# A change to a kernel

A Trainium2 kernel in raw Bass. Each change is traced through the code before it is run; then its result is given, and at the end why.

## The inputs

From the reference program:

~~~python
D_MODEL = 1024
BATCH = 1
SEQ = 256
DEPTH = 1
N_MIXERS = 4
MIX_WIDTH = D_MODEL // 4
HEAD_DIM = 64
N_HEADS = MIX_WIDTH // HEAD_DIM
CHUNK = 64
ROPE_THETA = 10000.0
NORM_EPS = 1e-6
NEG_INF = -1e30
CONV_W = 4
NSA_KV_GROUPS = 2
NSA_HPG = N_HEADS // NSA_KV_GROUPS
KV_WIDTH = NSA_KV_GROUPS * HEAD_DIM
CMP_LEN = 32
CMP_STRIDE = 16
SEL_BLOCK = 64
SEL_TOPK = 16
WINDOW = 512
WIN_QBLOCK = 128
SEL_QBLOCK = 32
FORCE_BONUS = 1e3
PEER_HEADS = 8
PEER_NKEYS = 128
PEER_EXPERTS = PEER_NKEYS * PEER_NKEYS
PEER_QDIM = 256
PEER_TOPK = 16
PEER_TCHUNK = 128
IN_WIDTHS = (
    MIX_WIDTH, MIX_WIDTH, MIX_WIDTH, MIX_WIDTH,
    MIX_WIDTH, MIX_WIDTH, MIX_WIDTH, N_HEADS, N_HEADS, MIX_WIDTH,
    MIX_WIDTH, KV_WIDTH, KV_WIDTH, KV_WIDTH, KV_WIDTH, KV_WIDTH, KV_WIDTH, 3 * N_HEADS,
    MIX_WIDTH, MIX_WIDTH, MIX_WIDTH, MIX_WIDTH,
)
IN_OFFSETS = tuple(int(v) for v in np.cumsum(IN_WIDTHS)[:-1])
N_IN = sum(IN_WIDTHS)
~~~

The reference program's inputs, by name, type and shape:

~~~text
x: float32 [1, 256, 1024]
norm1_g: float32 [1, 1024]
w_in: float32 [1, 1024, 4116]
hgrn_lb: float32 [1, 256]
hgrn_onorm_g: float32 [1, 256]
mlstm_conv_w: float32 [1, 4, 512]
mlstm_conv_b: float32 [1, 512]
mlstm_gate_b: float32 [1, 8]
mlstm_onorm_g: float32 [1, 256]
nsa_qnorm_g: float32 [1, 64]
nsa_knorm_g: float32 [1, 3, 64]
nsa_cmp_pe: float32 [1, 2, 32, 64]
nsa_cmp_w: float32 [1, 2, 2048, 64]
ret_onorm_g: float32 [1, 256]
w_up: float32 [1, 4, 256, 1024]
w_gate: float32 [1, 4, 1024, 1024]
w_out: float32 [1, 1024, 1024]
norm2_g: float32 [1, 1024]
peer_wq: float32 [1, 1024, 2048]
peer_keys: float32 [1, 8, 2, 128, 128]
peer_u: float32 [1, 16384, 1024]
peer_v: float32 [1, 16384, 1024]
~~~

## The kernel

This version passes the check below. Parts that the changes do not touch are left out, as marked.

~~~python
from contextlib import ExitStack
import concourse.bass as bass
from concourse import mybir
F32 = mybir.dt.float32
BF16 = mybir.dt.bfloat16
U32 = mybir.dt.uint32
ALU = mybir.AluOpType
ACT = mybir.ActivationFunctionType
AX = mybir.AxisListType.X
P = 128
T = 256
NT = T // P
D = 1024
KD = D // P
H = 4
HD = 64
NCMP = 15
CMPL = 32
CMPS = 16
PH = 8
PK = 16
NK = 128
EPS = 1e-6
NEG = -1e30
GONE = -3e38
SCALE = HD ** -0.5
SLOT = 4096
WSLOTS = 3
GROUP = 2
NG = NK // GROUP
URING = 4
TB = 4
WIDTHS = dict(hq=256, hf=256, hi=256, hg=256, mq=256, mk=256, mv=256, mi=4, mf=4, mo=256, nq=256,
              kc=128, vc=128, ks=128, vs=128, kw=128, vw=128, ng=12, rq=256, rk=256, rv=256, rg=256)
PROJ = [("hf", "hq"), ("rq", "rk"), ("nq", "ks", "kw"), ("mq", "mk"), ("kc", "vc", "mi", "mf", "ng"),
        ("rv", "hi"), ("vs", "vw", "mv"), ("hg", "mo"), ("rg",)]
RET, HG, ML, NSA = 3, 0, 1, 2
ORDER = [RET, HG, ML, NSA]
CONST_LATE = dict(ident=128, iota=128, iota16=16)
CONST_FRONT = dict(cos=64, sin=64, mneg=128, c01=384, retd=1536, reset=256, ones=256, cmpneg=32,
                   cmp01=32, sel=512, level=1024)
PARAMS = dict(g1=8, cw=16, cb=4, pe=64, gb=2, gh=256, gm=256, gr=256, gqk=512, gkc=128)
N_PROJ = 18
N_GATE = 16
SLOT_LAST = [1, 3, 5, 7, 10, 12, 14, 16, 17]
LEVELS = [0, 1, 2, 4, 8, 16, 32, 64, 128]
TR = {n: i for i, n in enumerate(
    ["rq", "rk", "qrot", "q", "ks", "kw", "mlgate", "mlden", "kcmp", "pc0", "pc1",
     "s0", "s1a", "s1b", "o3", "o0", "o1", "w0", "w1a", "w1b", "o2", "i", "g"])}
AV = {n: i for i, n in enumerate(["hg", "ret", "ml", "cmp", "sel", "win"])}
def offsets(table):
    out, at = {}, 0
    for name, n in table.items():
        out[name] = (at, n)
        at += n
    return out, at
def bcast(ap, n):
    return ap.unsqueeze(ap.ndim).to_broadcast([*ap.shape, n])
def repeat(ap, n, axis=1):
    shape = [*ap.shape]
    shape.insert(axis, n)
    return ap.unsqueeze(axis).to_broadcast(shape)
def build(nc, x, w_in, w_cmp, w_gate, w_up, w_out, wq, keys, u_tab, v_tab, g2, late, front, params, out):
# ... lines 64 to 66 left out
    with ExitStack() as ctx:
        def sem(name):
            return ctx.enter_context(nc.semaphore(name))
        TOP = 53200
        arena = ctx.enter_context(nc.sbuf_tensor("arena", [P, TOP], F32))
        ps = ctx.enter_context(nc.psum_tensor("ps", [P, 8, 512], F32))
        class Region:
            def __init__(self, start, end):
                self.at, self.end = start, end
            def take(self, n):
                a = self.at
                self.at += n
                assert self.at <= self.end, (self.at, self.end)
                return arena[:, a:a + n]
        hbuf = arena[:, 0:NK * T].rearrange("p (j t) -> p j t", t=T)
        peer = Region(NK * T, TOP)
        uring = peer.take(URING * GROUP * D).rearrange("p (s j n) -> p s j n", s=URING, j=GROUP)
        whi = peer.take(GROUP * D).bitcast(BF16).rearrange("p (s j n) -> p s j n", s=2, j=GROUP)
        wlo = peer.take(GROUP * D).bitcast(BF16).rearrange("p (s j n) -> p s j n", s=2, j=GROUP)
        xhi = peer.take(D).bitcast(BF16).rearrange("p (k t) -> p k t", k=KD)
        xlo = peer.take(D).bitcast(BF16).rearrange("p (k t) -> p k t", k=KD)
        ahi = peer.take(GROUP * T).bitcast(BF16).rearrange("p (s j t) -> p s j t", s=2, j=GROUP)
        alo = peer.take(GROUP * T).bitcast(BF16).rearrange("p (s j t) -> p s j t", s=2, j=GROUP)
        i1T, i2T, ghT, glT = (peer.take(T) for _ in range(4))
        iota_bf = peer.take(64).bitcast(BF16)
        oh1h, oh1l, oh2 = (peer.take(TB * NK).bitcast(BF16).rearrange("p (s t n) -> p s t n", s=2, t=TB)
                           for _ in range(3))
        top = peer.at
        xres = peer.take(NT * D).rearrange("p (a n) -> p a n", a=NT)
        late_sb = peer.take(n_late)
        g2_sb = peer.take(KD)
        rt = Region(16384, 32768)
        qT = arena[:, 12288:16384].rearrange("p (c t) -> p c t", t=T)
# ... lines 100 to 133 left out
        small = fr.take(512)
        def const(name):
            o, n = (off_late if name in off_late else off_front)[name]
            return (late_sb if name in off_late else front_sb)[:, o:o + n]
        def par(name):
            o, n = off_par[name]
            return par_sb[:, o:o + n]
# ... lines 141 to 180 left out
        def head_norm(o):
            return o.rearrange("p (g n) -> p g n", n=HD)
        def scored(ap4):
            return ps[:, 2:6, 0:384]
        x_loaded, consts_loaded, stored = sem("x_loaded"), sem("consts_loaded"), sem("stored")
        w_loaded = [sem(f"w_loaded{i}") for i in range(WSLOTS)]
        u_loaded = [sem(f"u_loaded{i}") for i in range(URING)]
# ... lines 188 to 213 left out
        xhi_ready, xlo_ready = sem("xhi_ready"), sem("xlo_ready")
        q_full, q_done, s_full, s_done = sem("q_full"), sem("q_done"), sem("s_full"), sem("s_done")
        vals_ready, g_exp, routed = sem("vals_ready"), sem("g_exp"), sem("routed")
        hi_ready, ulo_ready, vlo_ready = sem("hi_ready"), sem("ulo_ready"), sem("vlo_ready")
        ahi_ready, alo_ready = sem("ahi_ready"), sem("alo_ready")
        group_full, gelu_done = sem("group_full"), sem("gelu_done")
        oh_ready, g_full, g_taken, y2_full, y2_ready = (sem("oh_ready"), sem("g_full"), sem("g_taken"),
                                                        sem("y2_full"), sem("y2_ready"))
        stream = [(w_in[i], SLOT, (proj_full, SLOT_LAST[i] + 1)) for i in range(len(PROJ))]
        stream += [(w_cmp, SLOT, (cmp_full, 1))]
        CMP_SLOT = len(stream) - 1
        GATE_SLOT = len(stream)
        stream += [(w_gate[i], SLOT, (proj_full, N_PROJ + 2 * (i + 1))) for i in range(8)]
        UP_SLOT = len(stream)
        stream += [(w_up[i], SLOT, (up_full, 8 * (i + 1))) for i in range(2)]
        OUT_SLOT = len(stream)
        stream += [(w_out[i], SLOT, (y_full, 2 * (i + 1))) for i in range(2)]
        WQ_SLOT = len(stream)
        stream += [(wq[i], SLOT, (q_full, 2 * (i + 1))) for i in range(4)]
        KEY_SLOT = len(stream)
        stream += [(keys, 16 * NK, None)]
        def wait_slot(eng, n):
            eng.wait_ge(w_loaded[n % WSLOTS], 16 * (n // WSLOTS + 1))
        block = ctx.enter_context(nc.Block())
        @block.sync
        def _(sp):
            sp.dma_start(xres, x).then_inc(x_loaded, 16)
            for dst, src in ((late_sb, late), (front_sb, front), (par_sb, params), (g2_sb, g2)):
                sp.dma_start(dst, src).then_inc(consts_loaded, 16)
            for n, (src, size, _free) in enumerate(stream):
                if n >= WSLOTS:
                    free, value = stream[n - WSLOTS][2]
                    sp.wait_ge(free, value)
                elif n == 2:
                    sp.wait_ge(xt_full, 1)
                sp.dma_start(wslot(n)[:, 0:size], src).then_inc(w_loaded[n % WSLOTS], 16)
                if n == WQ_SLOT:
                    sp.wait_ge(up_add, 12)
                    sp.wait_ge(up_mul, 16)
                    for s in range(URING):
                        sp.dma_start(uring[:, s], u_tab[s].rearrange("p (j n) -> p j n", j=GROUP)
                                     ).then_inc(u_loaded[s], 16)
            for a in range(NT):
                sp.wait_ge(y2_ready, a + 1)
                sp.dma_start(out[a * P:(a + 1) * P, :], xres[:, a, :]).then_inc(stored, 16)
            sp.wait_ge(stored, 16 * NT)
        @block.tensor
        def _(pe):
            mm, tp = nc.tensor.matmul, nc.tensor.transpose
            def turn_x(src, ready_at):
                pe.wait_ge(xs_ready, ready_at)
                for k in range(KD):
                    for a in range(NT):
                        last = tp(ps[:, 2 + k // 2, (k % 2) * T + a * P:(k % 2) * T + (a + 1) * P],
                                  src[:, a, k * P:(k + 1) * P], ident)
                last.then_inc(xt_full, 1)
            def feature_tiles(bank, w, cols, rhs=xnT, width=P):
                for i, c in enumerate(cols):
                    for k in range(KD):
                        last = mm(ps[0:width, bank, i * T:(i + 1) * T], w[:, k, c:c + width], rhs[:, k, :],
                                  start=(k == 0), stop=(k == KD - 1))
                return last
            def token_tile(bank, col, w, a, c0, n, src=xnT):
                for k in range(KD):
                    last = mm(ps[:, bank, col:col + n], src[:, k, a * P:(a + 1) * P], w[:, k, c0:c0 + n],
                              start=(k == 0), stop=(k == KD - 1))
                return last
# ... lines 281 to 302 left out
            def gate(i):
                u = N_PROJ + i
                wait_slot(pe, GATE_SLOT + i // 2)
                pe.wait_ge(proj_done, u - 1)
                w = wslot(GATE_SLOT + i // 2).rearrange("p (k n) -> p k n", k=KD)
                c = (i % 2) * 256
                feature_tiles(u % 2, w, (c, c + P)).then_inc(proj_full, 1)
            def hg_level(li):
# ... lines 311 to 332 left out
                last.then_inc(hg_full, 1)
            def av(name, weights, values, blocks=None):
                n = AV[name]
                if n >= 1:
                    pe.wait_ge(av_taken, n)
                for a in range(NT):
                    for h in range(H):
                        parts = range(a + 1)
                        for s in parts:
                            last = mm(ps[:, 7, a * 256 + h * HD:a * 256 + (h + 1) * HD], weights(a, s, h),
                                      values(s, h), start=(s == 0), stop=(s == a))
                last.then_inc(av_full, 1)
            def tri(buf):
                return lambda a, s, h: buf[:, h, (a + s) * P:(a + s + 1) * P]
            def tr_begin(name):
                if TR[name]:
                    pe.wait_ge(tr_taken, TR[name])
            def turn_heads(name, src):
                tr_begin(name)
                for f in range(2):
                    for a in range(NT):
                        last = tp(ps[:, 6, f * T + a * P:f * T + (a + 1) * P], src(f, a), ident)
                last.then_inc(tr_full, 1)
            def full_scores(q, k, full):
                for h in range(H):
                    f, r = h // 2, slice(64 * (h % 2), 64 * (h % 2) + 64)
                    mm(ps[:, 2 + h, 0:T], k[r, f, 0:P], q[r, f, :], start=True, stop=True)
                    last = mm(ps[:, 2 + h, T:T + P], k[r, f, P:T], q[r, f, P:T], start=True, stop=True)
                last.then_inc(full, 1)
            def att_scores(n, which, a):
                b = 2 + 2 * (n % 2)
                if n >= 2:
                    pe.wait_ge(att_max, n - 1)
                for h in range(H):
                    f, r = h // 2, slice(64 * (h % 2), 64 * (h % 2) + 64)
                    w = (a + 1) * P
                    last = mm(ps[:, b + h % 2, f * T:f * T + w], attT[r, 2, f, a * P:(a + 1) * P],
                              attT[r, 4 + which, f, 0:w], start=True, stop=True)
                last.then_inc(att_full, 1)
            def att_turn(n, a, names):
                pe.wait_ge(att_exp, n + 1)
                p = att_s[n % 2].rearrange("p (h n) -> p h n", h=H)
                for s, name in enumerate(names):
                    tr_begin(name)
                    for h in range(H):
                        last = tp(ps[:, 6, h * P:(h + 1) * P], p[:, h, s * P:(s + 1) * P], ident)
                    last.then_inc(tr_full, 1)
# ... lines 380 to 392 left out
            def turn_out(name, m, ready_at):
                pe.wait_ge(o_ready, ready_at)
                turn_heads(name, lambda f, a: obuf[:, m, a * 256 + f * P:a * 256 + (f + 1) * P])
# ... lines 396 to 563 left out
            for u in range(8):
# ... lines 565 to 567 left out
                for c in range(4):
                    last = mm(ps[:, 2 + c4, c * NK:(c + 1) * NK], qT[:, 4 * c4 + c, a * P:(a + 1) * P],
                              kk[:, 4 * c4 + c, :], start=True, stop=True)
                last.then_inc(s_full, 1)
            pe.wait_ge(xhi_ready, 1)
            pe.wait_ge(xlo_ready, 1)
            def u_group(s, hi_at, lo_at, gelu_at):
                pe.wait_ge(hi_ready, hi_at)
                pe.wait_ge(ulo_ready, lo_at)
                if gelu_at is not None:
                    pe.wait_ge(gelu_done, gelu_at)
                for j in range(GROUP):
                    for k in range(KD):
                        o = ps[:, s % 2, j * T:(j + 1) * T]
                        h_, l_ = whi[:, s % 2, j, k * P:(k + 1) * P], wlo[:, s % 2, j, k * P:(k + 1) * P]
                        mm(o, h_, xhi[:, k, :], start=(k == 0), stop=False)
                        mm(o, h_, xlo[:, k, :], start=False, stop=False)
                        last = mm(o, l_, xhi[:, k, :], start=False, stop=(k == KD - 1))
                last.then_inc(group_full, 1)
            for s in range(4):
                u_group(s, s + 1, s + 1, s - 1 if s >= 2 else None)
            with pe.Fori(1, NG // 8) as i:
                for s in range(4):
                    g = i * 4 + s
                    u_group(s, g + 1, g + 1, g - 1)
            pe.wait_ge(routed, 1)
            tr_begin("i")
            for w in range(2):
# ... lines 596 to 601 left out
            last.then_inc(tr_full, 1)
            with pe.Fori(NG // 8, NG // 4) as i:
                for s in range(4):
                    g = i * 4 + s
                    u_group(s, g + 1, g + 1, g - 1)
            with pe.Fori(0, T // TB // 2) as i:
                for s in range(2):
                    pe.wait_ge(oh_ready, i * 2 + s + 1)
                    for t in range(TB):
                        o = ps[:, 6 + s, t * NK:(t + 1) * NK]
                        mm(o, oh1h[:, s, t, :], oh2[:, s, t, :], start=True, stop=False)
                        last = mm(o, oh1l[:, s, t, :], oh2[:, s, t, :], start=False, stop=True)
                    last.then_inc(g_full, 1)
            def v_group(s, g, first=False, final=False):
                pe.wait_ge(hi_ready, g + NG + 1)
                pe.wait_ge(vlo_ready, g + 1)
                pe.wait_ge(ahi_ready, g + 1)
                pe.wait_ge(alo_ready, g + 1)
                b = s % 2
                for j in range(GROUP):
                    for a in range(NT):
                        ah, al = ahi[:, b, j, a * P:(a + 1) * P], alo[:, b, j, a * P:(a + 1) * P]
                        st, en = first and j == 0, final and j == GROUP - 1
                        for c in range(2):
                            o = ps[:, 2 + 2 * a + c, :]
                            mm(o, ah, whi[:, b, j, c * 512:(c + 1) * 512], start=st, stop=False)
                            mm(o, ah, wlo[:, b, j, c * 512:(c + 1) * 512], start=False, stop=False)
                            last = mm(o, al, whi[:, b, j, c * 512:(c + 1) * 512], start=False, stop=en)
                last.then_inc(group_full, 1)
            pe.wait_ge(s_done, 8)
            for s in range(4):
                v_group(s, s, first=(s == 0))
            with pe.Fori(1, NG // 4 - 1) as i:
                for s in range(4):
                    v_group(s, i * 4 + s)
            for s in range(4):
                v_group(s, NG - 4 + s, final=(s == 3))
        @block.scalar
        def _(act):
            act_fn = nc.scalar.activation
            count = [0]
            def link(ins):
                count[0] += 1
                ins.then_inc(act_done, 1)
                act.wait_ge(act_done, count[0])
            def signal(ins, s, value):
                ins.then_inc(s, 1)
                act.wait_ge(s, value)
            def evacuate(u):
# ... lines 651 to 672 left out
            def gate(i):
                u = N_PROJ + i
                act.wait_ge(proj_full, u + 1)
                m, k = ORDER[i // 4], 2 * (i % 4)
                signal(act_fn(gates[:, m, k:k + 2, :].rearrange("p k t -> p (k t)"), ps[:, u % 2, :],
                              ACT.Sigmoid), proj_done, u + 1)
            def hg_exp(li):
# ... lines 680 to 684 left out
                L = LEVELS[li]
# ... lines 686 to 704 left out
                signal(last, hg_e_ready, li)
            def take_turned(name, dst, src=None, fn=ACT.Copy):
                act.wait_ge(tr_full, TR[name] + 1)
                signal(act_fn(dst, ps[:, 6, :] if src is None else src, fn), tr_taken, TR[name] + 1)
            def root(ready, at, dst, src, s):
                act.wait_ge(ready, at)
                signal(act_fn(dst, src, ACT.Sqrt), s, at)
            root(rms_ready, 1, small[:, 4:6], small[:, 2:4], root_ready)
# ... lines 713 to 771 left out
            def att_exps(n, a):
                act.wait_ge(att_max, n + 1)
                w = (a + 1) * P
                p = att_s[n % 2].rearrange("p (h n) -> p h n", h=H)
                for h in range(H):
                    last = act_fn(p[:, h, 0:w], p[:, h, 0:w], ACT.Exp, bias=nmx[:, n % 2, h:h + 1], scale=SCALE,
                                  accum_out=zsum[:, 1 + n // 2, a * H + h:a * H + h + 1])
                signal(last, att_exp, n + 1)
            def att_take(n, names):
                for s, name in enumerate(names):
                    take_turned(name, att_p[n % 2][:, s * 512:(s + 1) * 512])
# ... lines 783 to 792 left out
            def take_out(name, m):
                take_turned(name, outsT[:, m].rearrange("p f t -> p (f t)"))
# ... lines 795 to 808 left out
                   xhi_ready, 1)
            def high(s, at):
                act.wait_ge(u_loaded[s % 4], at)
                return act_fn(whi[:, s % 2].rearrange("p j n -> p (j n)"),
                              uring[:, s % 4].rearrange("p j n -> p (j n)"), ACT.Copy)
            high(0, 16).then_inc(hi_ready, 1)
            high(1, 16).then_inc(hi_ready, 1)
            for u in range(8):
                act.wait_ge(q_full, u + 1)
                act_fn(qT[:, 2 * u:2 * u + 2, :].rearrange("p c t -> p (c t)"), ps[:, u % 2, :], ACT.Copy
                       ).then_inc(q_done, 1)
            for u in range(8):
                act.wait_ge(s_full, u + 1)
                act_fn(s_sb[:, u // 4, 4 * (u % 4):4 * (u % 4) + 4, :].rearrange("p c n -> p (c n)"),
                       ps[:, 2 + u % 4, :], ACT.Copy).then_inc(s_done, 1)
            def reload(table, load, s):
                act.dma_start(uring[:, s], table[bass.ds(load, 1)].rearrange("o p (j n) -> p (o j) n", j=GROUP)
                              ).then_inc(u_loaded[s], 16)
            def u_step(i, s, table=u_tab, skip=0):
                g = i * 4 + s
                act.wait_ge(group_full, g + 1)
                reload(table, g + URING - skip, s)
                high(s + 2, i * 16 + (16 if s < 2 else 32)).then_inc(hi_ready, 1)
                act_fn(hbuf[:, bass.ds(g * GROUP, GROUP), :].rearrange("p j t -> p (j t)"), ps[:, s % 2, :],
                       ACT.Gelu).then_inc(gelu_done, 1)
            with act.Fori(0, NG // 8) as i:
                for s in range(4):
                    u_step(i, s)
            act.wait_ge(vals_ready, 1)
            signal(act_fn(vals.rearrange("p a c k -> p (a c k)"), vals.rearrange("p a c k -> p (a c k)"),
                          ACT.Exp), g_exp, 1)
            act.wait_ge(tr_taken, TR["g"] + 1)
            with act.Fori(NG // 8, NG // 4 - 1) as i:
                for s in range(4):
                    u_step(i, s)
            for s in range(4):
                u_step(NG // 4 - 1, s, v_tab, NG)
            def a_high(s, g):
                return act_fn(ahi[:, s % 2].rearrange("p j t -> p (j t)"),
                              hbuf[:, bass.ds(g * GROUP, GROUP), :].rearrange("p j t -> p (j t)"), ACT.Copy)
            act.wait_ge(g_taken, T // TB)
            a_high(0, 0).then_inc(ahi_ready, 1)
            a_high(1, 1).then_inc(ahi_ready, 1)
            def v_step(i, s, last=False):
                g = i * 4 + s
                act.wait_ge(group_full, g + NG + 1)
                if not last:
                    reload(v_tab, g + URING, s)
                high(s + 2, i * 16 + NG * 4 + (16 if s < 2 else 32)).then_inc(hi_ready, 1)
                a_high(s, g + 2).then_inc(ahi_ready, 1)
            with act.Fori(0, NG // 4 - 1) as i:
                for s in range(4):
                    v_step(i, s)
            v_step(NG // 4 - 1, 0, last=True)
            v_step(NG // 4 - 1, 1, last=True)
        @block.vector
        def _(dve):
            v = nc.vector
            count = [0]
            def link(ins):
                count[0] += 1
                ins.then_inc(dve_done, 1)
                dve.wait_ge(dve_done, count[0])
            def signal(ins, s, value):
                ins.then_inc(s, 1)
                dve.wait_ge(s, value)
            def rms(n, xs, st, g, dst):
# ... lines 876 to 890 left out
            def mean_squares(dst, src, n):
                link(v.tensor_reduce(dst, src, AX, ALU.add))
                return v.tensor_scalar(dst, dst, 1.0 / HD, EPS, ALU.mult, ALU.add)
# ... lines 894 to 905 left out
            def hg_diff(li):
                if li >= 3:
                    dve.wait_ge(hg_e_ready, li - 2)
                L = LEVELS[li]
# ... lines 910 to 919 left out
            def hg_query(li):
                dve.wait_ge(hg_e_ready, li)
                if li >= 3:
                    dve.wait_ge(hg_full, li - 1)
                signal(v.tensor_tensor(hg_qe[:, li % 2, :], hg_e[:, li % 2, :], hg_q, ALU.mult),
                       hg_qe_ready, li)
# ... lines 926 to 954 left out
            R = rows[0:4]
# ... lines 956 to 992 left out
            def out_norm(n, src, dst, gain):
                dve.wait_ge(o_square, n)
                signal(mean_squares(r8, head_norm(sqb), 8), o_ms, n)
                dve.wait_ge(o_root, n)
                link(v.reciprocal(r8, r8))
                ins = v.tensor_tensor(head_norm(dst), head_norm(src), bcast(r8, HD), ALU.mult)
                return ins
            def gain(dst, g):
                d3 = dst.rearrange("p (a n) -> p a n", a=NT)
                link(v.tensor_tensor(d3, d3, repeat(g, NT), ALU.mult))
# ... lines 1003 to 1028 left out
            for c in (0, 512):
                link(v.tensor_tensor(sgb[:, :, c:c + 256], sgb[:, :, c:c + 256], tmg[:, :, c:c + 256], ALU.mult))
            def gated(m, c, at):
                o = obuf[:, m, :].rearrange("p (a n) -> p a n", a=NT)
                signal(v.tensor_tensor(o, o, sgb[:, :, c:c + 256], ALU.mult), o_ready, at)
# ... lines 1034 to 1080 left out
            def att_mask(n, a):
                dve.wait_ge(att_full, n + 1)
                if n >= 2:
                    dve.wait_ge(tr_full, TR["s0"] + 1 if n == 2 else TR["s1b"] + 1)
                b = 2 + 2 * (n % 2)
                p4 = att_s[n % 2].rearrange("p (f r n) -> p f r n", f=2, r=2)
# ... lines 1087 to 1096 left out
            def weigh(i, name, first):
                z = zsum[:, i, :]
                link(v.reciprocal(z, z))
                z4 = z.rearrange("p (a h) -> p a h", a=NT)
                link(v.tensor_tensor(z4, z4, sgb[:, :, 768 + i:780:3], ALU.mult))
                dve.wait_ge(av_full, AV[name] + 1)
                o = obuf[:, NSA, :] if first else sqb
                signal(v.tensor_tensor(head_norm(o), head_norm(ps[:, 7, :]), bcast(z, HD), ALU.mult),
                       av_taken, AV[name] + 1)
# ... lines 1106 to 1137 left out
            link(v.tensor_copy(iota_bf, const("iota")))
            def top16(values, index, src, tmp):
                link(v.max(values[:, 0:8], src))
                link(v.max_index(index[:, 0:8], values[:, 0:8], src))
                link(v.match_replace(tmp, values[:, 0:8], src, GONE))
                link(v.max(values[:, 8:16], tmp))
                link(v.max_index(index[:, 8:16], values[:, 8:16], tmp))
# ... lines 1145 to 1185 left out
            link(v.tensor_copy(rounded, ps[:, 6, 0:T]))
            link(v.tensor_copy(ghT, rounded))
            signal(v.tensor_tensor(glT, ps[:, 6, 0:T], ghT, ALU.subtract), tr_taken, TR["g"] + 1)
            def one_hots(n, s):
                for t in range(TB):
                    c = bass.ds(n * TB + t, 1)
                    v.tensor_scalar(oh1h[:, s, t, :], iota_bf, i1T[:, c], ghT[:, c], ALU.is_equal, ALU.mult)
                    v.tensor_scalar(oh1l[:, s, t, :], iota_bf, i1T[:, c], glT[:, c], ALU.is_equal, ALU.mult)
                    ins = v.tensor_scalar(oh2[:, s, t, :], iota_bf, i2T[:, c], None, ALU.is_equal)
                ins.then_inc(oh_ready, 1)
            def times_g(n, s):
                dve.wait_ge(g_full, n + 1)
                h_ = hbuf[:, :, bass.ds(n * TB, TB)]
                v.tensor_tensor(h_, h_, ps[:, 6 + s, :].rearrange("p (t j) -> p j t", t=TB), ALU.mult
                                ).then_inc(g_taken, 1)
            dve.wait_ge(gelu_done, NG)
            one_hots(0, 0)
            with dve.Fori(0, T // TB // 2 - 1) as i:
                for s in range(2):
                    n = i * 2 + s
                    one_hots(n + 1, 1 - s)
                    times_g(n, s)
            one_hots(T // TB - 1, 1)
            times_g(T // TB - 2, 0)
            times_g(T // TB - 1, 1)
            def v_low(s, at, g):
                dve.wait_ge(u_loaded[s % 4], at)
                dve.wait_ge(hi_ready, g + NG + 1)
                v.tensor_tensor(wlo[:, s % 2].rearrange("p j n -> p (j n)"),
                                uring[:, s % 4].rearrange("p j n -> p (j n)"),
                                whi[:, s % 2].rearrange("p j n -> p (j n)"), ALU.subtract).then_inc(vlo_ready, 1)
            def a_low(s, g):
                dve.wait_ge(ahi_ready, g + 1)
                v.tensor_tensor(alo[:, s % 2].rearrange("p j t -> p (j t)"),
                                hbuf[:, bass.ds(g * GROUP, GROUP), :].rearrange("p j t -> p (j t)"),
                                ahi[:, s % 2].rearrange("p j t -> p (j t)"), ALU.subtract
                                ).then_inc(alo_ready, 1)
            dve.wait_ge(g_taken, T // TB)
            for s in range(2):
                v_low(s, NG * 4 + 16, s)
                a_low(s, s)
            def v_step(i, s):
                g = i * 4 + s
                dve.wait_ge(group_full, g + NG + 1)
                v_low(s + 2, i * 16 + NG * 4 + (16 if s < 2 else 32), g + 2)
                a_low(s, g + 2)
            with dve.Fori(0, NG // 4 - 1) as i:
                for s in range(4):
                    v_step(i, s)
            v_step(NG // 4 - 1, 0)
            v_step(NG // 4 - 1, 1)
            dve.wait_ge(group_full, 2 * NG)
            for a in range(NT):
                v.tensor_tensor(xres[:, a, :].rearrange("p (c n) -> p c n", c=2),
# ... lines 1240 to 1242 left out
        def _(pool):
            g = nc.gpsimd
            for li in range(1, 9):
                pool.wait_ge(hg_e_ready, li)
                if li >= 3:
                    pool.wait_ge(hg_full, li - 1)
                g.tensor_tensor(hg_ke[:, li % 2, :], hg_e[:, li % 2, :], hg_k, ALU.mult).then_inc(hg_ke_ready, 1)
            pool.wait_ge(proj_done, 9)
            pool.wait_ge(consts_loaded, 64)
            for w in range(2):
                for half in range(2):
                    pe_ = par("pe")[:, w * CMPL + half * CMPS:w * CMPL + (half + 1) * CMPS]
                    g.tensor_tensor(kcp[:, w, half, :].rearrange("p (n l) -> p n l", l=CMPS),
                                    fm_c[:, w, :].rearrange("p (n l) -> p n l", l=CMPS), repeat(pe_, T // CMPS),
                                    ALU.add).then_inc(kcp_ready, 1)
            pool.wait_ge(qk_normed, 1)
            cos4 = repeat(const("cos").rearrange("p (a n) -> p a n", a=NT), 16, axis=2)
            sin4 = repeat(const("sin").rearrange("p (a n) -> p a n", a=NT), 16, axis=2)
            g.tensor_copy(qn, tm[:, :, 512:768]).then_inc(qn_ready, 1)
            g.tensor_tensor(ropes[2], tmh[:, :, :, 0:32], sin4, ALU.mult).then_inc(rope_pool, 1)
            g.tensor_tensor(ropes[3], tmh[:, :, :, 32:64], cos4, ALU.mult).then_inc(rope_pool, 1)
            pool.wait_ge(roped, 2)
            for a in range(NT):
                g.tensor_copy(kdup[:, a], repeat(tmh[:, a, 12:16, :], 2, axis=2)).then_inc(kdup_ready, 1)
            for u in range(4, 16):
                k = 2 * (u % 4)
                pool.wait_ge(up_mul, u + 1)
                o = xnT[:, k:k + 2, :].rearrange("p k t -> p (k t)")
                if u >= 8:
                    pool.wait_ge(up_add, u - 7)
                g.tensor_tensor(o, o, mtmp[:, u % 3, :], ALU.add).then_inc(up_add, 1)
            def u_low(s, at, hi_at):
                pool.wait_ge(u_loaded[s % 4], at)
                pool.wait_ge(hi_ready, hi_at)
                g.tensor_tensor(wlo[:, s % 2].rearrange("p j n -> p (j n)"),
                                uring[:, s % 4].rearrange("p j n -> p (j n)"),
                                whi[:, s % 2].rearrange("p j n -> p (j n)"), ALU.subtract).then_inc(ulo_ready, 1)
            u_low(0, 16, 1)
            u_low(1, 16, 2)
            def u_step(i, s):
                gi = i * 4 + s
                pool.wait_ge(group_full, gi + 1)
                u_low(s + 2, i * 16 + (16 if s < 2 else 32), gi + 3)
            with pool.Fori(0, NG // 4 - 1) as i:
                for s in range(4):
                    u_step(i, s)
            u_step(NG // 4 - 1, 0)
            u_step(NG // 4 - 1, 1)
def kernel(x, norm1_g, w_in, hgrn_lb, hgrn_onorm_g, mlstm_conv_w, mlstm_conv_b, mlstm_gate_b,
           mlstm_onorm_g, nsa_qnorm_g, nsa_knorm_g, nsa_cmp_pe, nsa_cmp_w, ret_onorm_g, w_up,
           w_gate, w_out, norm2_g, peer_wq, peer_keys, peer_u, peer_v):
# ... lines 1294 to 1298 left out
    def tiles(w):
        return np.ascontiguousarray(w.reshape(-1, P, w.shape[1]).transpose(1, 0, 2))
    def slot(w):
        t = tiles(w).reshape(P, -1)
        return t
    col, at = {}, 0
# ... lines 1305 to 1387 left out
    args = [nc.dram_tensor(f"in_{n}", a.shape, mybir.dt.from_np(a.dtype), kind="ExternalInput").ap()
            for n, a in arrays.items()]
    out = nc.dram_tensor("out", (T, D), F32, kind="ExternalOutput").ap()
# ... lines 1391 to 1394 left out
~~~

## The check

Each version is built for the chip and then run in the instruction-level simulator with its race detector on. The run must end, and the outputs must be finite and agree with the reference within bounds. A version can fail by a data race, a semaphore race, a deadlock, NaN or inf, wrong values, a read of memory that it has not written, or a refusal by the build. The simulator fills memory that was never written with NaN and refuses most reads of bytes that still belong to an earlier tile.

## Change 1, to the kernel above

~~~diff
--- before.py
+++ after.py
@@ -29,7 +29,9 @@
 GROUP = 2
 NG = NK // GROUP
 URING = 4
-TB = 4
+TB = 8
+NJ = NK // 2
+NS = T // TB
 WIDTHS = dict(hq=256, hf=256, hi=256, hg=256, mq=256, mk=256, mv=256, mi=4, mf=4, mo=256, nq=256,
               kc=128, vc=128, ks=128, vs=128, kw=128, vw=128, ng=12, rq=256, rk=256, rv=256, rg=256)
 PROJ = [("hf", "hq"), ("rq", "rk"), ("nq", "ks", "kw"), ("mq", "mk"), ("kc", "vc", "mi", "mf", "ng"),
@@ -85,12 +87,12 @@
         wlo = peer.take(GROUP * D).bitcast(BF16).rearrange("p (s j n) -> p s j n", s=2, j=GROUP)
         xhi = peer.take(D).bitcast(BF16).rearrange("p (k t) -> p k t", k=KD)
         xlo = peer.take(D).bitcast(BF16).rearrange("p (k t) -> p k t", k=KD)
-        ahi = peer.take(GROUP * T).bitcast(BF16).rearrange("p (s j t) -> p s j t", s=2, j=GROUP)
-        alo = peer.take(GROUP * T).bitcast(BF16).rearrange("p (s j t) -> p s j t", s=2, j=GROUP)
+        ahi = xhi.rearrange("p k t -> p (k t)")[:, 0:2 * GROUP * T].rearrange("p (s j t) -> p s j t", s=2, j=GROUP)
+        alo = xlo.rearrange("p k t -> p (k t)")[:, 0:2 * GROUP * T].rearrange("p (s j t) -> p s j t", s=2, j=GROUP)
         i1T, i2T, ghT, glT = (peer.take(T) for _ in range(4))
         iota_bf = peer.take(64).bitcast(BF16)
-        oh1h, oh1l, oh2 = (peer.take(TB * NK).bitcast(BF16).rearrange("p (s t n) -> p s t n", s=2, t=TB)
-                           for _ in range(3))
+        oh1h, oh1l, oh2 = (peer.take(TB * n).bitcast(BF16).rearrange("p (s t n) -> p s t n", s=2, t=TB)
+                           for n in (NK, NK, NJ))
         top = peer.at
         xres = peer.take(NT * D).rearrange("p (a n) -> p a n", a=NT)
         late_sb = peer.take(n_late)
@@ -214,7 +216,7 @@
         xhi_ready, xlo_ready = sem("xhi_ready"), sem("xlo_ready")
         q_full, q_done, s_full, s_done = sem("q_full"), sem("q_done"), sem("s_full"), sem("s_done")
         vals_ready, g_exp, routed = sem("vals_ready"), sem("g_exp"), sem("routed")
-        hi_ready, ulo_ready, vlo_ready = sem("hi_ready"), sem("ulo_ready"), sem("vlo_ready")
+        hi_ready, lo_ready = sem("hi_ready"), sem("lo_ready")
         ahi_ready, alo_ready = sem("ahi_ready"), sem("alo_ready")
         group_full, gelu_done = sem("group_full"), sem("gelu_done")
         oh_ready, g_full, g_taken, y2_full, y2_ready = (sem("oh_ready"), sem("g_full"), sem("g_taken"),
@@ -571,12 +573,11 @@
                 last.then_inc(s_full, 1)
             pe.wait_ge(xhi_ready, 1)
             pe.wait_ge(xlo_ready, 1)
-            def u_group(s, hi_at, lo_at, gelu_at):
-                pe.wait_ge(hi_ready, hi_at)
-                pe.wait_ge(ulo_ready, lo_at)
-                if gelu_at is not None:
-                    pe.wait_ge(gelu_done, gelu_at)
+            def u_group(s, g, gelus=True):
+                if gelus:
+                    pe.wait_ge(gelu_done, g - 1)
                 for j in range(GROUP):
+                    pe.wait_ge(lo_ready, g * GROUP + j + 1)
                     for k in range(KD):
                         o = ps[:, s % 2, j * T:(j + 1) * T]
                         h_, l_ = whi[:, s % 2, j, k * P:(k + 1) * P], wlo[:, s % 2, j, k * P:(k + 1) * P]
@@ -584,12 +585,18 @@
                         mm(o, h_, xlo[:, k, :], start=False, stop=False)
                         last = mm(o, l_, xhi[:, k, :], start=False, stop=(k == KD - 1))
                 last.then_inc(group_full, 1)
+            def spread(s, n):
+                pe.wait_ge(oh_ready, n + 1)
+                for t in range(TB):
+                    o = ps[:, 6 + s % 2, t * NJ:(t + 1) * NJ]
+                    mm(o, oh1h[:, s % 2, t, :], oh2[:, s % 2, t, :], start=True, stop=False)
+                    last = mm(o, oh1l[:, s % 2, t, :], oh2[:, s % 2, t, :], start=False, stop=True)
+                last.then_inc(g_full, 1)
             for s in range(4):
-                u_group(s, s + 1, s + 1, s - 1 if s >= 2 else None)
+                u_group(s, s, gelus=s >= 2)
             with pe.Fori(1, NG // 8) as i:
                 for s in range(4):
-                    g = i * 4 + s
-                    u_group(s, g + 1, g + 1, g - 1)
+                    u_group(s, i * 4 + s)
             pe.wait_ge(routed, 1)
             tr_begin("i")
             for w in range(2):
@@ -602,23 +609,13 @@
             last.then_inc(tr_full, 1)
             with pe.Fori(NG // 8, NG // 4) as i:
                 for s in range(4):
-                    g = i * 4 + s
-                    u_group(s, g + 1, g + 1, g - 1)
-            with pe.Fori(0, T // TB // 2) as i:
-                for s in range(2):
-                    pe.wait_ge(oh_ready, i * 2 + s + 1)
-                    for t in range(TB):
-                        o = ps[:, 6 + s, t * NK:(t + 1) * NK]
-                        mm(o, oh1h[:, s, t, :], oh2[:, s, t, :], start=True, stop=False)
-                        last = mm(o, oh1l[:, s, t, :], oh2[:, s, t, :], start=False, stop=True)
-                    last.then_inc(g_full, 1)
+                    spread(s, i * 4 + s - NS)
+                    u_group(s, i * 4 + s)
             def v_group(s, g, first=False, final=False):
-                pe.wait_ge(hi_ready, g + NG + 1)
-                pe.wait_ge(vlo_ready, g + 1)
-                pe.wait_ge(ahi_ready, g + 1)
                 pe.wait_ge(alo_ready, g + 1)
                 b = s % 2
                 for j in range(GROUP):
+                    pe.wait_ge(lo_ready, g * GROUP + NK + j + 1)
                     for a in range(NT):
                         ah, al = ahi[:, b, j, a * P:(a + 1) * P], alo[:, b, j, a * P:(a + 1) * P]
                         st, en = first and j == 0, final and j == GROUP - 1
@@ -630,8 +627,13 @@
                 last.then_inc(group_full, 1)
             pe.wait_ge(s_done, 8)
             for s in range(4):
+                spread(s, NS + s)
                 v_group(s, s, first=(s == 0))
-            with pe.Fori(1, NG // 4 - 1) as i:
+            with pe.Fori(1, NG // 8) as i:
+                for s in range(4):
+                    spread(s, i * 4 + s + NS)
+                    v_group(s, i * 4 + s)
+            with pe.Fori(NG // 8, NG // 4 - 1) as i:
                 for s in range(4):
                     v_group(s, i * 4 + s)
             for s in range(4):
@@ -809,10 +811,10 @@
                    xhi_ready, 1)
             def high(s, at):
                 act.wait_ge(u_loaded[s % 4], at)
-                return act_fn(whi[:, s % 2].rearrange("p j n -> p (j n)"),
-                              uring[:, s % 4].rearrange("p j n -> p (j n)"), ACT.Copy)
-            high(0, 16).then_inc(hi_ready, 1)
-            high(1, 16).then_inc(hi_ready, 1)
+                for j in range(GROUP):
+                    act_fn(whi[:, s % 2, j], uring[:, s % 4, j], ACT.Copy).then_inc(hi_ready, 1)
+            high(0, 16)
+            high(1, 16)
             for u in range(8):
                 act.wait_ge(q_full, u + 1)
                 act_fn(qT[:, 2 * u:2 * u + 2, :].rearrange("p c t -> p (c t)"), ps[:, u % 2, :], ACT.Copy
@@ -827,10 +829,13 @@
             def u_step(i, s, table=u_tab, skip=0):
                 g = i * 4 + s
                 act.wait_ge(group_full, g + 1)
-                reload(table, g + URING - skip, s)
-                high(s + 2, i * 16 + (16 if s < 2 else 32)).then_inc(hi_ready, 1)
                 act_fn(hbuf[:, bass.ds(g * GROUP, GROUP), :].rearrange("p j t -> p (j t)"), ps[:, s % 2, :],
                        ACT.Gelu).then_inc(gelu_done, 1)
+                high(s + 2, i * 16 + (16 if s < 2 else 32))
+                act.wait_ge(lo_ready, g * GROUP + 2 * GROUP)
+                reload(table, g + 1 + URING - skip, (s + 1) % URING)
+            act.wait_ge(lo_ready, GROUP)
+            reload(u_tab, URING, 0)
             with act.Fori(0, NG // 8) as i:
                 for s in range(4):
                     u_step(i, s)
@@ -838,29 +843,39 @@
             signal(act_fn(vals.rearrange("p a c k -> p (a c k)"), vals.rearrange("p a c k -> p (a c k)"),
                           ACT.Exp), g_exp, 1)
             act.wait_ge(tr_taken, TR["g"] + 1)
-            with act.Fori(NG // 8, NG // 4 - 1) as i:
+            with act.Fori(NG // 8, NG // 4 - 2) as i:
                 for s in range(4):
                     u_step(i, s)
-            for s in range(4):
-                u_step(NG // 4 - 1, s, v_tab, NG)
+            for g in range(NG - 8, NG):
+                late_ = g + 1 + URING >= NG
+                u_step(g // 4, g % 4, v_tab if late_ else u_tab, NG if late_ else 0)
             def a_high(s, g):
-                return act_fn(ahi[:, s % 2].rearrange("p j t -> p (j t)"),
-                              hbuf[:, bass.ds(g * GROUP, GROUP), :].rearrange("p j t -> p (j t)"), ACT.Copy)
-            act.wait_ge(g_taken, T // TB)
-            a_high(0, 0).then_inc(ahi_ready, 1)
-            a_high(1, 1).then_inc(ahi_ready, 1)
-            def v_step(i, s, last=False):
+                act_fn(ahi[:, s % 2].rearrange("p j t -> p (j t)"),
+                       hbuf[:, bass.ds(g * GROUP, GROUP), :].rearrange("p j t -> p (j t)"), ACT.Copy
+                       ).then_inc(ahi_ready, 1)
+            act.wait_ge(g_taken, NS)
+            a_high(0, 0)
+            a_high(1, 1)
+            def v_step(i, s, loads=True):
                 g = i * 4 + s
                 act.wait_ge(group_full, g + NG + 1)
-                if not last:
-                    reload(v_tab, g + URING, s)
-                high(s + 2, i * 16 + NG * 4 + (16 if s < 2 else 32)).then_inc(hi_ready, 1)
-                a_high(s, g + 2).then_inc(ahi_ready, 1)
-            with act.Fori(0, NG // 4 - 1) as i:
+                a_high(s, g + 2)
+                high(s + 2, i * 16 + NG * 4 + (16 if s < 2 else 32))
+                if loads:
+                    act.wait_ge(lo_ready, g * GROUP + NK + 2 * GROUP)
+                    reload(v_tab, g + 1 + URING, (s + 1) % URING)
+            with act.Fori(0, NG // 8 - 1) as i:
                 for s in range(4):
                     v_step(i, s)
-            v_step(NG // 4 - 1, 0, last=True)
-            v_step(NG // 4 - 1, 1, last=True)
+            for s in range(4):
+                if s == 2:
+                    act.wait_ge(g_taken, 2 * NS)
+                v_step(NG // 8 - 1, s)
+            with act.Fori(NG // 8, NG // 4 - 2) as i:
+                for s in range(4):
+                    v_step(i, s)
+            for g in range(NG - 8, NG - 2):
+                v_step(g // 4, g % 4, loads=g + 1 + URING < NG)
         @block.vector
         def _(dve):
             v = nc.vector
@@ -1186,54 +1201,53 @@
             link(v.tensor_copy(rounded, ps[:, 6, 0:T]))
             link(v.tensor_copy(ghT, rounded))
             signal(v.tensor_tensor(glT, ps[:, 6, 0:T], ghT, ALU.subtract), tr_taken, TR["g"] + 1)
-            def one_hots(n, s):
+            def one_hots(s, n, half):
                 for t in range(TB):
                     c = bass.ds(n * TB + t, 1)
                     v.tensor_scalar(oh1h[:, s, t, :], iota_bf, i1T[:, c], ghT[:, c], ALU.is_equal, ALU.mult)
                     v.tensor_scalar(oh1l[:, s, t, :], iota_bf, i1T[:, c], glT[:, c], ALU.is_equal, ALU.mult)
-                    ins = v.tensor_scalar(oh2[:, s, t, :], iota_bf, i2T[:, c], None, ALU.is_equal)
-                ins.then_inc(oh_ready, 1)
-            def times_g(n, s):
-                dve.wait_ge(g_full, n + 1)
-                h_ = hbuf[:, :, bass.ds(n * TB, TB)]
+                v.tensor_tensor(oh2[:, s], repeat(const("iota")[:, half * NJ:(half + 1) * NJ], TB),
+                                bcast(i2T[:, bass.ds(n * TB, TB)], NJ), ALU.is_equal).then_inc(oh_ready, 1)
+            def times_g(s, n, half):
+                dve.wait_ge(g_full, n + half * NS + 1)
+                h_ = hbuf[:, half * NJ:(half + 1) * NJ, bass.ds(n * TB, TB)]
                 v.tensor_tensor(h_, h_, ps[:, 6 + s, :].rearrange("p (t j) -> p j t", t=TB), ALU.mult
                                 ).then_inc(g_taken, 1)
-            dve.wait_ge(gelu_done, NG)
-            one_hots(0, 0)
-            with dve.Fori(0, T // TB // 2 - 1) as i:
+            one_hots(0, 0, 0)
+            dve.wait_ge(gelu_done, NG // 2)
+            with dve.Fori(0, NS // 2 - 1) as i:
                 for s in range(2):
-                    n = i * 2 + s
-                    one_hots(n + 1, 1 - s)
-                    times_g(n, s)
-            one_hots(T // TB - 1, 1)
-            times_g(T // TB - 2, 0)
-            times_g(T // TB - 1, 1)
-            def v_low(s, at, g):
-                dve.wait_ge(u_loaded[s % 4], at)
-                dve.wait_ge(hi_ready, g + NG + 1)
-                v.tensor_tensor(wlo[:, s % 2].rearrange("p j n -> p (j n)"),
-                                uring[:, s % 4].rearrange("p j n -> p (j n)"),
-                                whi[:, s % 2].rearrange("p j n -> p (j n)"), ALU.subtract).then_inc(vlo_ready, 1)
+                    one_hots(1 - s, i * 2 + s + 1, 0)
+                    times_g(s, i * 2 + s, 0)
+            one_hots(1, NS - 1, 0)
+            times_g(0, NS - 2, 0)
+            one_hots(0, 0, 1)
+            times_g(1, NS - 1, 0)
             def a_low(s, g):
                 dve.wait_ge(ahi_ready, g + 1)
                 v.tensor_tensor(alo[:, s % 2].rearrange("p j t -> p (j t)"),
                                 hbuf[:, bass.ds(g * GROUP, GROUP), :].rearrange("p j t -> p (j t)"),
                                 ahi[:, s % 2].rearrange("p j t -> p (j t)"), ALU.subtract
                                 ).then_inc(alo_ready, 1)
-            dve.wait_ge(g_taken, T // TB)
-            for s in range(2):
-                v_low(s, NG * 4 + 16, s)
-                a_low(s, s)
-            def v_step(i, s):
-                g = i * 4 + s
+            a_low(0, 0)
+            a_low(1, 1)
+            def v_step(i, s, spreads=False):
+                g = i * 2 + s
+                if spreads:
+                    one_hots(1 - s, g + 1, 1)
+                    times_g(s, g, 1)
                 dve.wait_ge(group_full, g + NG + 1)
-                v_low(s + 2, i * 16 + NG * 4 + (16 if s < 2 else 32), g + 2)
                 a_low(s, g + 2)
-            with dve.Fori(0, NG // 4 - 1) as i:
-                for s in range(4):
+            dve.wait_ge(gelu_done, NG)
+            with dve.Fori(0, NS // 2 - 1) as i:
+                for s in range(2):
+                    v_step(i, s, spreads=True)
+            v_step(NS // 2 - 1, 0, spreads=True)
+            times_g(1, NS - 1, 1)
+            v_step(NS // 2 - 1, 1)
+            with dve.Fori(NS // 2, NG // 2 - 1) as i:
+                for s in range(2):
                     v_step(i, s)
-            v_step(NG // 4 - 1, 0)
-            v_step(NG // 4 - 1, 1)
             dve.wait_ge(group_full, 2 * NG)
             for a in range(NT):
                 v.tensor_tensor(xres[:, a, :].rearrange("p (c n) -> p c n", c=2),
@@ -1271,23 +1285,23 @@
                 if u >= 8:
                     pool.wait_ge(up_add, u - 7)
                 g.tensor_tensor(o, o, mtmp[:, u % 3, :], ALU.add).then_inc(up_add, 1)
-            def u_low(s, at, hi_at):
+            def low(s, at, hi_at):
                 pool.wait_ge(u_loaded[s % 4], at)
-                pool.wait_ge(hi_ready, hi_at)
-                g.tensor_tensor(wlo[:, s % 2].rearrange("p j n -> p (j n)"),
-                                uring[:, s % 4].rearrange("p j n -> p (j n)"),
-                                whi[:, s % 2].rearrange("p j n -> p (j n)"), ALU.subtract).then_inc(ulo_ready, 1)
-            u_low(0, 16, 1)
-            u_low(1, 16, 2)
-            def u_step(i, s):
-                gi = i * 4 + s
-                pool.wait_ge(group_full, gi + 1)
-                u_low(s + 2, i * 16 + (16 if s < 2 else 32), gi + 3)
-            with pool.Fori(0, NG // 4 - 1) as i:
+                for j in range(GROUP):
+                    pool.wait_ge(hi_ready, hi_at + j)
+                    g.tensor_tensor(wlo[:, s % 2, j], uring[:, s % 4, j], whi[:, s % 2, j], ALU.subtract
+                                    ).then_inc(lo_ready, 1)
+            low(0, 16, 1)
+            low(1, 16, GROUP + 1)
+            def step(i, s):
+                l = i * 4 + s
+                pool.wait_ge(group_full, l + 1)
+                low(s + 2, i * 16 + (16 if s < 2 else 32), l * GROUP + 2 * GROUP + 1)
+            with pool.Fori(0, NG // 2 - 1) as i:
                 for s in range(4):
-                    u_step(i, s)
-            u_step(NG // 4 - 1, 0)
-            u_step(NG // 4 - 1, 1)
+                    step(i, s)
+            step(NG // 2 - 1, 0)
+            step(NG // 2 - 1, 1)
 def kernel(x, norm1_g, w_in, hgrn_lb, hgrn_onorm_g, mlstm_conv_w, mlstm_conv_b, mlstm_gate_b,
            mlstm_onorm_g, nsa_qnorm_g, nsa_knorm_g, nsa_cmp_pe, nsa_cmp_w, ret_onorm_g, w_up,
            w_gate, w_out, norm2_g, peer_wq, peer_keys, peer_u, peer_v):
~~~

### Trace

1. The hunks, in order.
- Constants: `TB` 4 to 8; `NJ` = 64, `NS` = 32.
- Arena: `ahi`, `alo` become views of the first 1024 bf16 of `xhi`, `xlo`; the one-hot buffers are resized, with `oh2` 64 wide.
- Semaphores: `lo_ready` replaces `ulo_ready` and `vlo_ready`.
- PE `u_group`: waits on `lo_ready` per j. New `spread` writes bank 6 or 7 and runs before u groups 32..63 and v groups 0..31.
- PE `v_group`: waits on `alo_ready` and `lo_ready` only.
- ACT: `high` increments `hi_ready` per j; gelu is moved before `high`; reloads go one slot ahead after a `lo_ready` wait; the v part waits on `g_taken` in two stages (32, 64).
- DVE: one-hots and `times_g` are split in two halves; the second half is interleaved with `a_low`; `v_low` is removed.
- Pool: `low` covers all 128 groups.

2. Space. The `ahi` and `alo` takes fall away: 2 x 512 = 1024 words. One-hots were 3 x 512 = 1536 words and become 8 x (128+128+64) = 2560, which is 1024 more. The net is zero, so `top` does not move.

3. Does `ahi` overwrite an `xhi` still being read? The last reader is u_group 63. ACT's `u_step` for g=63 has `act.wait_ge(group_full, g + 1)` = 64, and `a_high(0, 0)` follows it on ACT. DVE's `a_low` waits `ahi_ready`, which carries that order to `alo` over `xlo`. This closes.

4. New DVE operand shapes. `repeat(const("iota")[:, ...64], TB)` is [P,8,64]; `bcast(i2T[:, 8 columns], NJ)` is [P,8,64]; `oh2[:, s]` is [P,8,64]. All are SBUF, full partitions. `iota` sits in `late_sb`, loaded under `consts_loaded`, and the copy to `iota_bf` already read it on this engine. PSUM output per t is 64 columns and 8 x 64 = 512, one bank. Each t's start/accumulate pair finishes before the next t starts, so cleared bits in the bank harm no open sum.

5. The ring. `reload(table, g + 1 + URING, (s + 1) % URING)` at g=0 puts load 5 in slot 1, after `lo_ready` 4, so groups 0 and 1 have been subtracted; Pool had waited on `hi_ready` for those, so ACT's read is done too. Load 4 to slot 0 comes after `lo_ready` 2. At g=58 the load is u 63; at g=59 `late_` holds and index 59+5-64 = 0 of v. In the v part g=58 loads v 63 and g=59 loads nothing. Each slot gets 32 loads, 512 in all; Pool's last ring wait in the loop, i=30, s=3, is 30*16+32 = 512. At i=31, s=1 it is 31*16+16 = 512. Closed.

6. `lo_ready` and `hi_ready` counts. Pool `low` for group l+2 waits `hi_ready` from 2l+5, and group l+2's first half is increment 2(l+2)+1 = 2l+5. PE's u group g waits 2g+j+1; v group g waits 2g+128+j+1; total 256. Since Pool waits `hi_ready` before it increments, PE's removed `hi_ready` wait is covered. The ACT wait 2g+4 needs low of group g+1, which needs `group_full` g, and `u_loaded` and `hi_ready` increments whose instructions were issued earlier. No cycle there.

7. The gelu and PSUM banks 0, 1. u_group g waits `gelu_done` g-1, so gelu g-2, the reader of the same bank, is finished. For g=33 it is 32, reached by ACT's step 31, which precedes ACT's wait for the router. PE passes `routed` between groups 31 and 32. Closed.

8. Spread, first half. n = g-32 runs 0..31. `one_hots(0, 0, 0)` comes before `dve.wait_ge(gelu_done, NG // 2)` = 32, so PE's `spread(0, 0)` is not held. At a middle trip n=10, `one_hots` 10 is issued after `times_g` 8, which waited `g_full` 9, so slot 0 is free; bank 6 was read by that `times_g`. The end: `one_hots(1, 31, 0)`, `times_g(0, 30, 0)` waits 31, `one_hots(0, 0, 1)` reuses slot 0 safely, `times_g(1, 31, 0)` waits 32. `g_taken` reaches 32. The rows touched are j 0..63, while later gelus write j 64..127. Disjoint.

9. Start of the v part. ACT passes `g_taken` 32, issues `a_high` 0 and 1, and `ahi_ready` becomes 2. DVE `a_low` 0 and 1 follow. `times_g` of half 1 starts after `gelu_done` 64. PE's spread n=32 needs `oh_ready` 33, already given; n=33 needs `one_hots(1, 1, 1)`, issued in the first DVE `v_step`. It moves.

10. Does the ACT wait for the second half meet its producer? ACT runs `Fori(0, NG // 8 - 1)`, g = 0..27, then g=28 and 29, issuing `a_high` up to group 31: `ahi_ready` = 32. Before g=30 it executes `act.wait_ge(g_taken, 2 * NS)` = 64.

11. DVE in the same span. `Fori(0, NS // 2 - 1)` is i = 0..14, so g = 0..29: 30 calls of `times_g`, giving `g_taken` = 62. Then `v_step(NS // 2 - 1, 0, spreads=True)` has g = 30: `one_hots(1, 31, 1)`, `times_g(0, 30, 1)` giving 63, `dve.wait_ge(group_full, 95)`, then `a_low(0, 32)`. The 64th `times_g` is the next source line, `times_g(1, NS - 1, 1)`.

12. `a_low(0, 32)` begins `dve.wait_ge(ahi_ready, g + 1)` = 33. The 33rd increment is `a_high(2, 32)` in ACT's `v_step` g=30, behind ACT's wait for 64. So ACT holds at 63 of 64, and DVE holds at 32 of 33 before the instruction that would bring 64.

13. Can anything else supply either count? `g_taken` is incremented only in `times_g` on DVE, `ahi_ready` only in `a_high` on ACT. PE reaches `spread(3, 63)` because `oh_ready` is 64, finishes v group 31 with `group_full` 96, then waits `alo_ready` 33 while it is 32. Pool stops on `group_full` 97. No engine can release the pair, on any schedule.

14. Ranking. The ring, the aliases, the banks and the half split all close, and no earlier fault appears in the printed lines. The circular wait between `a_low(0, 32)` and `act.wait_ge(g_taken, 2 * NS)` is certain. The forecast is a hang about half-way through the v groups.

Verdict before the run: it deadlocks (chance of passing: 3 in 100).

### Result

The version deadlocked.

~~~text
DeadlockException: Deadlock detected!
simulate(): machine quiescent with 8 timeline(s) still parked — deadlock:
  Core 0: DVE waits for ACT, ACT waits for DVE.
  The program has branches, so an instruction said to be still to come may never run.
  Core 0: DVE is stuck at I-5787 (TensorTensor, kernel.py:1228): ahi_ready (Sem188) is 32 and must be >= 33. ACT I-3691 (Activation, kernel.py:853) would add 1, but comes 1 instruction after I-3690, where ACT is stuck; 11 more instructions would add to it.
  Core 0: ACT is stuck at I-3690 (EventSemaphore, just before kernel.py:853): g_taken (Sem194) is 63 and must be >= 64. DVE I-5789 (TensorTensor, kernel.py:1214) would add 1, but comes 1 instruction after I-5787, where DVE is stuck.
  Core 0: SP is stuck at I-116 (DMACopy, kernel.py:260): y2_ready (Sem196) is 0 and must be >= 1. DVE I-5835 (TensorTensor, kernel.py:1253) would add 1, but comes 16 instructions after I-5787, where DVE is stuck; 1 more instruction would add to it.
  Core 0: PL is stuck at I-5966 (TensorTensor, kernel.py:1292): hi_ready (Sem186) is 192 and must be >= 193. ACT I-3693 (Activation, kernel.py:815) would add 1, but comes 2 instructions after I-3690, where ACT is stuck; 23 more instructions would add to it.
  Core 0: PE is stuck at I-6031 (FusedRegOps, just before kernel.py:624): alo_ready (Sem189) is 32 and must be >= 33. DVE I-5787 (TensorTensor, kernel.py:1228) would add 1, but DVE is stuck at it; 3 more instructions would add to it.
~~~

## Trying a fix

Steps 10 to 12 found it: ACT at I-3690 needs `g_taken` 64 and has 63; DVE at I-5787 needs `ahi_ready` 33 and has 32. Both last `times_g` calls must precede `a_low(0, 32)`, because ACT's wait guards real reads of the second half and has to stay.

~~~diff
--- before.py
+++ after.py
@@ -1243,6 +1243,8 @@
                 for s in range(2):
                     v_step(i, s, spreads=True)
-            v_step(NS // 2 - 1, 0, spreads=True)
+            one_hots(1, NS - 1, 1)
+            times_g(0, NS - 2, 1)
             times_g(1, NS - 1, 1)
+            v_step(NS // 2 - 1, 0)
             v_step(NS // 2 - 1, 1)
             with dve.Fori(NS // 2, NG // 2 - 1) as i:
~~~

The last `times_g` waits `g_full` 64. PE's `spread(3, 63)` needs `oh_ready` 64 and v group 30, whose `alo_ready` 31 is already given, so neither needs `a_low(0, 32)`. `g_taken` then reaches 64 and ACT goes on. Counts stay: `oh_ready` 64, `ahi_ready` and `alo_ready` 64, `lo_ready` 256, `group_full` 128. The remaining risk is a fault in v groups 32 to 63 or in the values, which the hang hid; the recount shows none. Chance of passing: 90 in 100.

The patched version passed the check.

The run confirms that the cycle is gone and that the counts of v groups 32 to 63 close; it was in the simulator, not on a chip. The patch cures the fault and gives up no overlap: `a_low(0, 32)` needs `ahi_ready` 33, which ACT's wait for all 64 `times_g` calls already held back. The half split and the interleaving stay.

## Why change 1 failed

The deciding rule comes from the code: each of the two counts has one producing engine, and each producer's next increment is behind the other engine's wait. Before the change DVE ran every `times_g` before its first `a_low`, and ACT's single `g_taken` wait preceded its first `a_high`. The Trainium skill's page "Debugging Trainium Hangs" lists an unsatisfiable set of semaphore waits as a cause of hangs, so a chip would hang too (not run).

The trace in hindsight. The forecast was right, by the real cause: steps 10 to 12 decided it.

Step 13 is false in "Pool stops on `group_full` 97". Pool stops at `hi_ready` 193 with 192 present. That is l = 94 (2 x 94 + 5 = 193), the low part of v group 32, whose `high` ACT has not issued. Pool had only needed `group_full` 95. The conclusion that nothing releases the pair stands.

The failing run got as far as v group 32, so the ring, the `lo_ready` counts and the first-half spread do not block earlier. The patched version keeps those lines, so they pass the check too.

To carry over. When interleaving moves a producer's increments into steps that also wait on the consumer, count both semaphores at each of the two engines' waits: here the 64th `g_taken` had to be issued before the wait for the 33rd `ahi_ready`.
